# A change to a kernel

A Trainium2 kernel in raw Bass. Each change is traced through the code before it is run; then its result is given, and at the end why.

## The inputs

From the reference program:

~~~python
D_MODEL = 1024
BATCH = 1
SEQ = 512
DEPTH = 2
D_MIX = D_MODEL
DN_HEADS = 4
DN_DK = 128
DN_DV = 128
DN_CONV = 4
DN_CHUNK = 64
DN_WIDTH = DN_HEADS * DN_DV
DN_KEY_WIDTH = DN_HEADS * DN_DK
GLA_HEADS = 4
GLA_DK = 64
GLA_DV = 128
GLA_GATE_RANK = 16
GLA_TAU = 16.0
GLA_CHUNK = 16
GLA_WIDTH = GLA_HEADS * GLA_DV
GLA_KEY_WIDTH = GLA_HEADS * GLA_DK
IN_SIZES = (DN_KEY_WIDTH, DN_KEY_WIDTH, DN_WIDTH,
            DN_WIDTH,
            DN_HEADS, DN_HEADS,
            GLA_KEY_WIDTH, GLA_KEY_WIDTH, GLA_WIDTH,
            GLA_WIDTH,
            GLA_GATE_RANK)
D_IN_PROJ = 3 * 512 + 512 + 4 + 4 + 256 + 256 + 512 + 512 + 16
DEEPNORM_ALPHA = (2.0 * DEPTH) ** 0.25
DEEPNORM_BETA = (8.0 * DEPTH) ** -0.25
NORM_EPS = 1e-6
N_MIXERS = 3
BLOCK = 128
EPS = 1e-6
NEG = -1e30
SB_HEADS = 16
SB_HEAD_DIM = 64
DIL_GROUPS = ((128, 1), (512, 4), (2048, 16))
DIL_HEADS = 8
DIL_HEAD_DIM = 64
N_BUCKETS = 32
BUCKET_MAX_DIST = 2048
MLA_HEADS = 16
MLA_Q_RANK = 384
def setup_inputs(seed=0):
    out = dict(first_inputs(seed))
    for name, value in second_inputs(seed + 1).items():
        if name != "x":
            out[name + "_2"] = value
    return out
def setup_inputs(seed=0):
    import zlib
    import numpy as np
    out = dict(_drawn_inputs(seed))
    spreads = {}
    factors = {'gla_gate_b': 3.691, 'dn_norm_g': 7.785, 'gla_norm_g': 8.0}
    for name, (base, spread) in spreads.items():
        noise = np.random.default_rng([zlib.crc32(name.encode()), seed]).standard_normal(out[name].shape)
        drawn = base * np.exp(spread * noise) if base else spread * noise
        out[name] = __import__('jax').numpy.asarray(drawn.astype(out[name].dtype))
    for name, factor in factors.items():
        out[name] = (out[name] * factor).astype(out[name].dtype)
    return out
~~~

## The kernel

This version passes the check below. Parts that the changes do not touch are left out, as marked.

~~~python
import math
from collections import Counter, namedtuple
from contextlib import ExitStack, contextmanager
import numpy as np
import concourse.bass as bass
from concourse import mybir
F32 = mybir.dt.float32
F32R = mybir.dt.float32r
I32 = mybir.dt.int32
ALU = mybir.AluOpType
ACT = mybir.ActivationFunctionType
AX_X = mybir.AxisListType.X
P = 128
# ... lines 14 to 16 left out
TT = T // P
LAYERS = 2
CHUNK = 2048
NORM_EPS = 1e-6
HEADS = 4
# ... lines 22 to 30 left out
DIL_HEADS = 8
DIL_GROUPS = 3
DIL_RATES = (1, 4, 16)
ORDER = (1, 4, 4)
# ... lines 35 to 62 left out
LEVELS = (1, 2, 4, 8, 16, 32, 64)
# ... lines 64 to 71 left out
H_RESET = H_LEVEL + 2 * P * len(LEVELS)
# ... lines 73 to 79 left out
def constants():
# ... lines 81 to 94 left out
    for n, s in enumerate(LEVELS):
# ... lines 96 to 152 left out
class Stream:
    def __init__(self, k, weights, base, chunks, cols, pieces, inputs, source, ahead, ready=0):
# ... lines 155 to 158 left out
        self.weights, self.base, self.chunks, self.cols = weights, base, chunks, cols
# ... lines 160 to 163 left out
    def load(self, sp, s, between=None):
        def body(i):
            for u in range(2):
# ... lines 167 to 171 left out
                sp.dma_start(self.raw[:, u, 0:self.cols], self.weights[self.base + c]).then_inc(self.landed[u], 16)
# ... lines 173 to 180 left out
        if self.ahead is not None:
            weights, index, cols = self.ahead
            for u in range(2):
                sp.wait_ge(s.split, self.chunks - 1 + u - self.ready)
                sp.dma_start(self.raw[:, u, 0:cols], weights[index + u]).then_inc(self.next_landed[u], 16)
# ... lines 186 to 188 left out
    def high(self, act, s, c, u):
# ... lines 190 to 192 left out
        act.copy(self.whi[:, u, 0:self.cols], self.raw[:, u, 0:self.cols]).then_inc(s.high, 1)
# ... lines 194 to 198 left out
    def low(self, dve, s, c, u):
        dve.wait_ge(s.high, c + 1 - self.ready)
        dve.tensor_tensor(self.wlo[:, u, 0:self.cols], self.raw[:, u, 0:self.cols],
                          self.whi[:, u, 0:self.cols].bitcast(F32), ALU.subtract).then_inc(s.split, 1)
# ... lines 203 to 244 left out
            pe.matmul(out, a[0], w[0][:, b], start=k == 0, stop=False)
            pe.matmul(out, a[1], w[0][:, b], start=False, stop=False)
            mm = pe.matmul(out, a[0], w[1][:, b], start=False, stop=k == KD - 1)
        return mm
    def token_block(self, pe, out, u, t, b, k):
        w = [x[:, u, b * T:(b + 1) * T] for x in (self.whi, self.wlo)]
        a = [x[:, k, t * P:(t + 1) * P] for x in (self.ahi, self.alo)]
        pe.matmul(out, a[0], w[0], start=k == 0, stop=False)
        pe.matmul(out, a[1], w[0], start=False, stop=False)
        return pe.matmul(out, a[0], w[1], start=False, stop=k == KD - 1)
    def wake(self, pe):
        for _ in range(WAKE):
            pe.matmul(self.k.ps[:, 6], self.k.x[:, 0, 0:P], self.k.x[:, 1], start=True, stop=True)
    def products(self, pe, s, i, ps, freed=None, per_tile=1):
        for u in range(2):
            pe.wait_ge(s.split, 2 * i + u + 1)
            for n in range(2):
                tile = 4 * i + 2 * u + n
                if not (static(i) and i == 0):
                    pe.wait_ge(freed or s.freed, per_tile * (tile - 3))
                out = ps[:, 2 * u + n]
                self.feature_tile(pe, out, u, KD * n, KD, 0, True, True,
                                  s.in_lo if static(i) and tile == 0 else None).then_inc(s.made, 1)
    def token_products(self, pe, s, i, ps, tokens=None):
        for u in range(2):
            pe.wait_ge(s.split, 2 * i + u + 1)
            for t in range(TT):
                if u == 0:
                    pe.wait_ge(s.freed, 4 * i + t - 3)
                mm = self.token_tile(pe, ps[:, t], u, t, tokens)
                if u == 1:
                    mm.then_inc(s.made, 1)
GEMM = ("split", "in_hi", "in_lo", "high", "made", "freed")
@contextmanager
def operands(nc, k, inputs):
    with ExitStack() as stack:
        k.ahi = stack.enter_context(sbuf(nc, "inputs_high", [P, inputs, T], F32R))
        k.alo = stack.enter_context(sbuf(nc, "inputs_low", [P, inputs, T], F32R))
        yield
        k.landed, k.next_landed = k.next_landed, k.landed
def hybrid_projections(nc, k, layer, h, gla):
    ps, par, con, x = k.ps, h.par, k.con, k.x
    ident, ones, eps = con[:, K_IDENT:K_IDENT + P], con[:, K_ONES:K_ONES + P], con[:, K_EPS:K_EPS + 1]
    reset = k.hcon[:, H_RESET:H_RESET + T]
    taps = par[:, C_TAP:C_TAP + 4 * QKV].rearrange("p (w c a) -> p w c a", w=4, a=1)
    n_levels = len(LEVELS)
    n_pairs = TT * (n_levels + 1)
# ... lines 292 to 298 stand in the diff
        y = stack.enter_context(sbuf(nc, "conv", [P, 4, T], F32))
        sq = stack.enter_context(sbuf(nc, "squares", [P, 4, T], F32))
        inv = stack.enter_context(sbuf(nc, "inverse_norm", [P, 4, T], F32))
        small = stack.enter_context(sbuf(nc, "gate_rank_and_logits", [P, T], F32))
        gt = stack.enter_context(sbuf(nc, "gate_steps", [P, 8, 16], F32))
        ba = h.ba[:].rearrange("p (t c) -> p t c", t=TT)
        def b16(n):
            return gt[:, n].rearrange("p (t h) -> p t h", t=TT)
# ... lines 307 to 312 stand in the diff
        bsum = lx
        q, kk = h.gqk[:, 0:2], h.gqk[:, 2:4]
        cq = [v.rearrange("p f (t i) -> p (f t) i", i=P) for v in (bsum, kend)]
        def lower(v, n):
            return v.rearrange("p h (b i) -> p (h b) i", i=2 * LEVELS[n])[:, :, 0:LEVELS[n]]
# ... lines 318 to 324 stand in the diff
            return [j for j in range(n_pairs) if 2 + pair_place(j) // (2 * KD) == c]
        with nc.Block() as block:
            def park(sp):
                sp.wait_ge(s.new_x, KD)
                sp.dma_start(k.x_parked, x[:]).then_inc(s.parked, 16)
            @block.sync
            def _(sp):
                if layer == 0:
                    for u in range(2):
                        sp.wait_ge(k.x_landed[u], 16)
                    sp.dma_start(k.x_parked, x[:]).then_inc(s.parked, 16)
                    st.load(sp, s)
                    sp.wait_ge(k.late, 80)
                else:
                    st.load(sp, s, lambda: park(sp))
            @block.tensor
            def _(pe):
# ... lines 342 to 367 stand in the diff
                    if j >= 4:
                        pe.wait_ge(s.inv_ln, j - 3)
                    elif j == 0:
                        pe.wait_ge(s.taken, n_pairs)
                        pe.wait_ge(s.turned_read, 2)
                        pe.wait_ge(s.gcol, 1)
                    pe.matmul(ps[:, 4 + j % 4], ones, sq[:, j % 4], start=True, stop=True).then_inc(s.square_sum, 1)
                def beside(c, b):
                    if 2 <= c < first_conv:
                        for j in pairs_of(c):
                            if pair_place(j) == 2 * KD * (c - 2) + b:
                                pair(j)
                    elif c == 7 and b == 8:
                        pe.wait_ge(s.k_end, 1)
                        pe.wait_ge(s.taken, n_pairs)
                        for f in range(2):
                            for t in range(TT):
                                mm = pe.transpose(ps[:, 4 + f, t * P:(t + 1) * P], kend[:, f, t * P:(t + 1) * P], ident)
                            mm.then_inc(s.turned, 1)
                    elif c == 8 and b == 8:
                        pe.wait_ge(s.g_ready, 1)
                        pe.matmul(ps[:, 6, 0:16], k.hcon[:, H_INCL:H_INCL + P], h.g[:].rearrange("p t h -> p (t h)"),
                                  start=True, stop=True).then_inc(s.gcol_sum, 1)
                    elif c in (9, 10) and b in (5, 13):
                        sum_squares(2 * (c - 9) + b // 8)
                    elif c == 12 and b in (3, 6, 9, 12):
                        sum_squares(3 + b // 3)
                def small_rows(tiles):
                    for j in tiles:
                        if layer == 0 and j % (KD // 2) == 0:
                            pe.wait_ge(k.x_landed[j // (KD // 2)], 16)
                        part = slice(ROW_TILE * (j % ROW_TILES), ROW_TILE * (j % ROW_TILES + 1))
                        mm = pe.matmul(ps[part, 4], par[:, C_SMALL + j * N_SMALL:C_SMALL + (j + 1) * N_SMALL],
                                       x[:, j], start=j < ROW_TILES, stop=j >= KD - ROW_TILES)
                        if j == KD - 1:
                            mm.then_inc(s.small, 1)
                def logits():
                    pe.wait_ge(s.small_out, 1)
                    for f in range(2):
                        mm = pe.matmul(ps[:, 6 + f], h.w2[:, f * P:(f + 1) * P], small[:], start=True, stop=True)
                    mm.then_inc(s.logits, 1)
                if layer == 0:
                    pe.wait_ge(k.first_params, 32)
                    small_rows(range(KD))
                behind = 3
                for step in range(KD + behind):
                    if step < KD:
# ... lines 415 to 460 left out
            def _(act):
                def falls(n):
                    act.wait_ge(s.apart, 2 * n + 2)
                    act.activation(fall[:, n % 2], fall[:, n % 2], ACT.Exp, scale=1.0 / GLA_TAU).then_inc(s.falls, 1)
# ... lines 465 to 549 left out
                for slot in range(2):
                    act.copy(ks[:, slot], kk).then_inc(s.slot_filled, 1)
                    if layer:
                        falls(slot)
                        if slot == 0:
                            st.high(act, s, 3, 1)
                if layer == 0:
                    falls(0)
                    falls(1)
                    st.high(act, s, 3, 1)
                falls(2)
                gla_v(0)
                st.high(act, s, 4, 0)
                gla_v(1)
                gla_v(2)
                falls(3)
                gla_v(3)
                act.wait_ge(s.parked, 16)
                act.wait_ge(s.in_lo, KD)
                for c in range(4, first_conv):
                    st.high(act, s, c + 1, (c + 1) % 2)
                    if c == 5:
                        falls(5)
                    elif c == 6:
                        act.activation(gla.q_sum[:], bsum, ACT.Exp, scale=1.0 / GLA_TAU).then_inc(s.end_exp, 1)
                        act.wait_ge(s.end_arg, 1)
                        act.activation(kend, kend, ACT.Exp, scale=1.0 / GLA_TAU).then_inc(s.end_exp, 1)
                        act.activation(gla.f_last[:], cq[0][:, :, P - 1].rearrange("p (f t) -> p f t", f=2), ACT.Exp,
                                       scale=1.0 / GLA_TAU).then_inc(s.end_exp, 1)
                    gate(2 * c)
                    if c == 5:
                        falls(6)
                    if c == 4:
                        falls(4)
                        act.wait_ge(s.small_out, 2)
                        act.activation(b16(0), ba[:, :, 0:HEADS], ACT.Exp, scale=-1.0).then_inc(s.gate_act, 1)
                        act.activation(gt[:, 7, 0:HEADS], par[:, C_ALOG:C_ALOG + HEADS], ACT.Exp).then_inc(s.gate_act, 1)
                    gate(2 * c + 1)
                    if c == 4:
                        act.wait_ge(s.gate_dve, 1)
                        act.activation(b16(2), b16(1), ACT.Abs).then_inc(s.gate_act, 1)
                    if c == 5:
                        act.wait_ge(s.gate_act, 3)
                        act.activation(b16(3), b16(2), ACT.Exp, scale=-1.0).then_inc(s.gate_act, 1)
                        act.wait_ge(s.gate_act, 4)
                        act.activation(b16(4), b16(3), ACT.Ln, bias=con[:, K_ONE:K_ONE + 1]).then_inc(s.gate_act, 1)
                for c in range(first_conv, end_conv):
# ... lines 597 to 603 stand in the diff
                            act.wait_ge(s.turned, f + 1)
                            act.copy(gla.k_end[:, :, f], ps[:, 4 + f].rearrange("p (t d) -> p t d", t=TT)) \
                                .then_inc(s.turned_read, 1)
                    if c == 12:
                        inverse(4)
                        inverse(5)
                    tap(tile)
                    if c == 12:
                        inverse(6)
                        inverse(7)
                    tap(tile + 1)
                    if c < 11:
                        for n in range(2):
                            silu(tile + n)
                            if c < 10:
                                act.wait_ge(s.freed, tile + n + 9)
                                act.activation(x[:, tile + n], x[:, tile + n], ACT.Silu).then_inc(s.z_silu, 1)
                        for n in range(2):
                            square(tile + n)
                    elif c == 11:
                        exp_and_log(act)
                        for j in range(4):
                            inverse(j)
                for tile in range(8, QKV):
                    silu(tile)
                last_gate(6)
                last_gate(7)
            @block.vector
            def _(dve):
                def take(j):
                    n, t = j // TT, j % TT
                    dve.wait_ge(s.pair, j + 1)
                    b = pair_bank(j)
                    if n:
# ... lines 638 to 644 stand in the diff
                        dve.wait_ge(s.filled, 1)
                        dst = gla.scores[:, t].rearrange("p (y f) i -> p y f i", y=2)
                        src = ps[:, b:b + 2, 0:2 * P].rearrange("p y (f i) -> p y f i", f=2)
                        mask = ident.bitcast(I32).unsqueeze(1).unsqueeze(1).to_broadcast([P, 2, 2, P])
                    dve.copy_predicated(dst, mask, src).then_inc(s.taken, 1)
                def apart(n):
                    size = LEVELS[n]
                    low, up = (part(bsum, n) for part in (lower, upper))
# ... lines 653 to 659 stand in the diff
                    dve.wait_ge(s.tap, tile + 1)
                    for back in (1, 2, 3):
                        if back > 1:
                            dve.wait_ge(s.conv, 3 * tile + back - 1)
                        dve.scalar_tensor_tensor(y[:, tile % 4, back:], ps[:, (2 * first_conv + tile) % 4, 0:T - back], taps[:, 3 - back, tile],
                                                 y[:, tile % 4, back:], ALU.mult, ALU.add).then_inc(s.conv, 1)
                def normed(j):
                    dve.wait_ge(s.inv_norm, j + 1)
                    dve.tensor_tensor(h.qkv[:, j], h.qkv[:, j], inv[:, j % 4], ALU.mult).then_inc(s.normed, 1)
                if layer == 0:
                    dve.memset(gla.scores[:], 0.0).then_inc(s.filled, 1)
                    st.low(dve, s, 0, 0)
                    st.input_low(dve, s, 0, KD // 2)
                    st.low(dve, s, 1, 1)
                    st.input_low(dve, s, KD // 2, KD)
                    dve.wait_ge(k.late, 80)
                else:
                    for j in range(KD):
                        if j >= 3:
                            dve.wait_ge(s.left_over, j - 2)
                        dve.tensor_tensor(x[:, j], x[:, j], k.norm[:, 1], ALU.mult).then_inc(s.scaled_x, 1)
                        if j + 3 < KD:
                            dve.tensor_tensor(x[:, j + 3], x[:, j + 3], k.norm[:, 0], ALU.subtract).then_inc(s.left_over, 1)
                        if j >= 1:
                            dve.wait_ge(s.new_x, j)
                            st.input_low(dve, s, j - 1, j)
                        if j == 2:
                            st.low(dve, s, 1, 1)
                    dve.wait_ge(s.new_x, KD)
                    st.input_low(dve, s, KD - 1, KD)
                    dve.memset(gla.scores[:], 0.0).then_inc(s.filled, 1)
                dve.wait_ge(s.act_step, 5)
                dve.scalar_tensor_tensor(lx, lx, 0.0, la, ALU.min, ALU.subtract).then_inc(s.log_f, 1)
                dve.wait_ge(s.log_f, 1)
                for f in range(2):
                    dve.tensor_tensor_scan(bsum[:, f], reset, lx[:, f], 0.0, ALU.mult, ALU.add).then_inc(s.sums, 1)
                if layer:
                    st.low(dve, s, 2, 0)
                dve.wait_ge(s.sums, 2)
                apart(0)
                apart(1)
                if layer == 0:
                    st.low(dve, s, 2, 0)
                for c in range(2, first_conv):
                    if c != 3:
                        st.low(dve, s, c + 1, (c + 1) % 2)
                    if c == 4:
                        dve.wait_ge(s.small_out, 2)
                        dtb = par[:, C_DTB:C_DTB + HEADS].unsqueeze(1).to_broadcast([P, TT, HEADS])
                        dve.tensor_tensor(b16(1), ba[:, :, HEADS:], dtb, ALU.add).then_inc(s.gate_dve, 1)
                    elif c == 6:
                        dve.wait_ge(s.gate_act, 1)
                        dve.tensor_scalar(b16(5), b16(0), 1.0, None, ALU.add).then_inc(s.gate_dve, 1)
                        dve.wait_ge(s.gate_dve, 2)
                        dve.reciprocal(h.beta[:], b16(5)).then_inc(s.gate_dve, 1)
                        dve.wait_ge(s.gate_act, 5)
                        dve.scalar_tensor_tensor(b16(6), b16(1), 0.0, b16(4), ALU.max, ALU.add).then_inc(s.gate_dve, 1)
                        dve.wait_ge(s.gate_dve, 4)
                        rate = gt[:, 7, 0:HEADS].unsqueeze(1).to_broadcast([P, TT, HEADS])
                        dve.scalar_tensor_tensor(h.g[:], b16(6), -1.0, rate, ALU.mult, ALU.mult).then_inc(s.g_ready, 1)
                    for j in pairs_of(c):
                        take(j)
                        if j == 7:
                            st.low(dve, s, 4, 0)
# ... lines 724 to 730 stand in the diff
                            dve.wait_ge(s.end_exp, 2)
                            dve.tensor_tensor(kend, kend, kk, ALU.mult).then_inc(s.k_end, 1)
                dve.tensor_tensor(gla.q_sum[:], gla.q_sum[:], q, ALU.mult).then_inc(s.end_arg, 1)
                for c in range(first_conv, end_conv):
                    tile = 2 * (c - first_conv)
                    st.low(dve, s, c + 1, (c + 1) % 2)
                    if c == 12:
                        normed(4)
                        normed(5)
                    conv(tile)
                    if c == 12:
                        normed(6)
                        normed(7)
                    conv(tile + 1)
                    if c == 8:
                        dve.wait_ge(s.gcol_sum, 1)
                        dve.tensor_copy(h.gcol[:], ps[:, 6, 0:16].rearrange("p (t h) -> p t h", t=TT)).then_inc(s.gcol, 1)
                    if c == 11:
                        for j in range(4):
# ... lines 750 to 755 stand in the diff
                    if n < 2:
# ... lines 757 to 766 stand in the diff
    ps, par, con = k.ps, h.par, k.con
    ident, incl = con[:, K_IDENT:K_IDENT + P], k.hcon[:, H_INCL:H_INCL + P]
    q, kk, v = h.qkv[:, 0:4], h.qkv[:, 4:8], h.qkv[:, 8:12]
    with ExitStack() as stack, phase(
            nc, "row", "row_exp", "diff", "row_read", "decay", "masked", "kb", "scaled", "turned", "turned_read",
            "last_arg", "last_exp", "pair", "pair_read", "coupled") as s:
        def sb(name, shape):
            return stack.enter_context(sbuf(nc, name, shape, F32))
        beta, g, gcol = h.beta, h.g, h.gcol
        erow, kb = [k.raw[:, u].rearrange("p (h i) -> p h i", h=HEADS) for u in range(2)]
        decay = a.inv_t
        coupling = v.rearrange("p t (h i) -> p t h i", h=HEADS)
        last = sb("to_last", [P, 2, HEADS, TT])
        with nc.Block() as block:
            @block.scalar
            def _(act):
                def turned(n):
                    hd = n % HEADS
                    act.wait_ge(s.turned, n + 1)
                    for t in range(TT):
                        col = beta[:, t, hd:hd + 1] if n < HEADS else last[:, 1, hd, t:t + 1]
                        dst = a.vb if n < HEADS else a.kdec
                        ins = act.activation(dst[:, t, hd], ps[:, 6 + n % 2, t * P:(t + 1) * P], ACT.Copy, scale=col)
                    ins.then_inc(s.turned_read, 1)
                exp_and_log(act)
                for n in range(HEADS + 1):
                    if n < HEADS:
                        act.wait_ge(s.row, 2 * n + 1)
                        act.activation(erow[:, n], ps[:, (2 * n) % 4], ACT.Exp).then_inc(s.row_exp, 1)
                    if n >= 1:
                        act.wait_ge(s.diff, 4 * n)
                        act.activation(decay[:, :, n - 1], decay[:, :, n - 1], ACT.Exp).then_inc(s.decay, 1)
                    if n < HEADS:
                        turned(n)
                act.wait_ge(s.last_arg, HEADS)
                act.activation(last[:, 1], last[:, 0], ACT.Exp).then_inc(s.last_exp, 1)
                act.wait_ge(s.last_exp, 1)
                for n in range(HEADS, 2 * HEADS):
                    turned(n)
            @block.vector
            def _(dve):
                for n in range(HEADS):
                    row = ps[:, (2 * n) % 4].rearrange("p (t i) -> p t i", t=TT)
                    dve.wait_ge(s.row_exp, n + 1)
                    for t in range(TT):
                        dve.tensor_scalar(decay[:, t, n], row[:, t], gcol[:, t, n:n + 1], 0.0,
                                          ALU.subtract, ALU.min).then_inc(s.diff, 1)
# ... lines 814 to 817 left out
                    dve.tensor_tensor(a.kbg[:, n], kb[:, n], erow[:, n], ALU.mult).then_inc(s.scaled, 1)
                for n in range(2 * TT):
                    t = n % TT
                    dve.wait_ge(s.pair, n + 1)
# ... lines 822 to 826 left out
            def _(pool):
# ... lines 828 to 831 left out
                for n in range(HEADS):
                    pool.wait_ge(s.row_exp, n + 1)
                    pool.tensor_tensor(a.qg[:, n], q[:, n], erow[:, n], ALU.mult).then_inc(s.scaled, 1)
                    pool.tensor_copy(a.elast[:, n], erow[:, n].rearrange("p (t i) -> p t i", t=TT)[:, :, P - 1]) \
                        .then_inc(s.scaled, 1)
# ... lines 837 to 842 left out
            def _(pe):
# ... lines 844 to 852 left out
                def turn(n):
                    src = v if n < HEADS else kk
                    if n >= 2:
                        pe.wait_ge(s.turned_read, n - 1)
                    for t in range(TT):
                        mm = pe.transpose(ps[:, 6 + n % 2, t * P:(t + 1) * P],
                                          src[:, n % HEADS, t * P:(t + 1) * P], ident)
# ... lines 860 to 873 left out
                for n in range(2 * TT):
                    cols = slice((n % TT) * P, (n % TT + 1) * P)
                    if n >= 2:
                        pe.wait_ge(s.pair_read, n - 1)
                    for hd in range(HEADS):
                        mm = pe.matmul(ps[:, n % 2, hd * P:(hd + 1) * P], kk[:, hd, cols],
                                       (kb if n < TT else q)[:, hd, cols], start=True, stop=True)
                    mm.then_inc(s.pair, 1)
                    if n in (1, 3):
                        turn(HEADS + 2 + n // 2)
def solve(nc, k, layer, h, a):
    ps, con = k.ps, k.con
    ident = con[:, K_IDENT:K_IDENT + P]
    n_levels = len(LEVELS)
    last = n_levels - 1
    mid = last - 1
    half, quarter = P // 2, P // 4
    first_step, steps, behind = TT, TT * n_levels, 2
    with ExitStack() as stack, phase(
# ... lines 893 to 897 left out
        def lower(v, n):
            return v.rearrange("p h (b i) -> p (h b) i", i=2 * LEVELS[n])[:, :, 0:LEVELS[n]]
        def upper(v, n):
            return v.rearrange("p h (b i) -> p (h b) i", i=2 * LEVELS[n])[:, :, LEVELS[n]:]
        def corners():
            return [slice(half * r, half * r + half) for r in range(2)]
        def halves(r):
            return slice(half * r, half * r + quarter), slice(half * r + quarter, half * (r + 1))
# ... lines 906 to 909 left out
        with nc.Block() as block:
# ... lines 911 to 988 left out
            def _(dve):
# ... lines 990 to 994 left out
                def update(n, t):
# ... lines 996 to 1006 left out
                    else:
                        xl = lower(x[:, t], n)
                        dve.tensor_tensor(xl, xl, lower(both_bank(t, 0), n), ALU.subtract).then_inc(s.inv, 1)
                        xu, new = upper(xt[:, t], n), upper(both_bank(t, 1), n)
# ... lines 1011 to 1025 left out
def scans(nc, k, h, a, gla, squares):
    ps = k.ps
    with ExitStack() as stack, phase(nc, "zero", "carried", "rest", "solved", "values", "out", "out_copy", "added", "state",
# ... lines 1029 to 1035 left out
        with nc.Block() as block:
            @block.tensor
            def _(pe):
                def gla_adds(t):
                    for hd in range(HEADS):
                        mm = pe.matmul(bank(4 + 2 * (t % 2))[:, hd], gla.k_end[:, t, hd // 2],
                                       h.gv[:, t, hd * P:(hd + 1) * P], start=True, stop=True)
                    mm.then_inc(s.gla_added, 1)
                def gla_outputs(t, heads, last):
                    cols = slice(t * P, (t + 1) * P)
                    for hd in heads:
                        out = bank(5 + 2 * (t % 2))[:, hd]
                        if t:
                            pe.matmul(out, gst[:, hd], gla.q_sum[:, hd // 2, cols], start=True, stop=False)
# ... lines 1050 to 1052 left out
                for t in range(TT):
                    cols = slice(t * P, (t + 1) * P)
                    st = states[t % 2]
                    if t:
                        pe.wait_ge(s.state, HEADS * (t - 1) + 1)
                        for hd in range(HEADS):
                            mm = pe.matmul(bank(0)[:, hd], a.kbg[:, hd, cols], st[:, hd], start=True, stop=True)
# ... lines 1060 to 1081 left out
                    for hd in range(HEADS):
                        if t:
                            pe.matmul(bank(3)[:, hd], st[:, hd], a.qg[:, hd, cols], start=True, stop=False)
# ... lines 1085 to 1090 left out
            def _(dve):
# ... lines 1092 to 1107 left out
                def gla_state(t, heads):
                    for hd in heads:
                        rows = slice(64 * (hd % 2), 64 * (hd % 2) + 64)
                        dve.scalar_tensor_tensor(gst[rows, hd], gst[rows, hd], gla.f_last[rows, hd // 2, t:t + 1],
                                                 bank(4 + 2 * (t % 2))[rows, hd], ALU.mult, ALU.add) \
# ... lines 1113 to 1117 left out
                for y in range(2):
                    rows = slice(64 * y, 64 * y + 64)
                    dve.tensor_copy(gst.rearrange("p (f y) i -> p y f i", y=2)[rows, y],
                                    bank(4).rearrange("p (f y) i -> p y f i", y=2)[rows, y]).then_inc(s.gla_state, 1)
# ... lines 1122 to 1139 left out
                for mixer in range(2):
                    heads, cols = slice(mixer * HEADS, (mixer + 1) * HEADS), slice(end * P, (end + 1) * P)
                    dve.wait_ge(copied(mixer), end + 1)
                    dve.tensor_tensor(squares[mixer][:, :, cols], h.qkv[:, heads, cols], h.qkv[:, heads, cols],
# ... lines 1144 to 1160 left out
            def _(pool):
                for t in range(end):
                    for mixer in range(2):
                        heads, cols = slice(mixer * HEADS, (mixer + 1) * HEADS), slice(t * P, (t + 1) * P)
                        pool.wait_ge(copied(mixer), t + 1)
                        pool.tensor_tensor(squares[mixer][:, :, cols], h.qkv[:, heads, cols], h.qkv[:, heads, cols],
                                           ALU.mult).then_inc(s.squared, 1)
def gate_outputs(dve, s, k, h, t, mixers, copied=None):
    for mixer in mixers:
        gain = C_GLG if mixer else C_DNG
        heads, cols = slice(mixer * HEADS, (mixer + 1) * HEADS), slice(t * P, (t + 1) * P)
        if copied is not None:
            dve.wait_ge(copied(mixer), t + 1)
        dve.scalar_tensor_tensor(k.x[:, heads, cols], h.qkv[:, heads, cols], h.par[:, gain:gain + 1],
                                 k.x[:, heads, cols], ALU.mult, ALU.mult).then_inc(s.gated, 1)
def norms_and_output(nc, k, layer, h, squares):
    ps, con, par, x = k.ps, k.con, h.par, k.x
# ... lines 1178 to 1181 left out
    with operands(nc, k, KD), ExitStack() as stack, phase(
# ... lines 1183 to 1185 left out
        before = stack.enter_context(sbuf(nc, "residual_back", [P, KD, T], F32))
# ... lines 1187 to 1191 left out
        def strip(hd):
            return slice(ROW_TILE * hd, ROW_TILE * (hd + 1))
        with nc.Block() as block:
# ... lines 1195 to 1199 left out
            def _(pe):
                def sums(mixer):
# ... lines 1202 to 1213 left out
                sums(0)
                sums(1)
# ... lines 1216 to 1363 left out
    ps = k.ps
# ... lines 1365 to 1421 left out
def hybrid_layer(nc, k, layer):
    with ExitStack() as stack:
# ... lines 1424 to 1430 left out
        with ExitStack() as inner:
            def sb2(name, shape):
                return inner.enter_context(sbuf(nc, name, shape, F32))
            gla = named(scores=sb2("gla_scores", [P, TT, HEADS, P]), q_sum=sb2("q_sum", [P, 2, T]),
                        f_last=sb2("f_last", [P, 2, TT]), k_end=sb2("k_end", [P, TT, 2, P]))
# ... lines 1436 to 1462 left out
def rms_norm(nc, k, m, gain, store):
    ps, x = k.ps, k.x
    ident = k.con[:, K_IDENT:K_IDENT + P]
    by_pool, by_tensor, by_vector = (0, 2, 4, 5), (1, 3, 6), (7,)
    with phase(nc, "scaled", "scaled_in_bank", "summed", "done", "done_act", "done_pool", "stored") as s:
        with nc.Block() as block:
# ... lines 1469 to 1476 left out
            def _(pe):
                for n, j in enumerate(by_tensor):
                    pe.matmul(ps[:, n], ident, x[:, j], start=True, stop=False)
                for n, j in enumerate(by_tensor):
                    pe.wait_ge(s.scaled, j + 1)
# ... lines 1482 to 1490 left out
            def _(dve):
                for j in range(KD):
# ... lines 1493 to 1498 left out
                    else:
                        dve.scalar_tensor_tensor(m[:, j], m[:, j], g, ps[:, 6], ALU.mult, ALU.mult).then_inc(s.scaled, 1)
            @block.gpsimd
            def _(pool):
                for j in by_pool:
                    pool.wait_ge(s.scaled, j + 1)
                    pool.tensor_tensor(x[:, j], x[:, j], m[:, j], ALU.add).then_inc(s.done_pool, 1)
def stick_projections(nc, k, squares, qk, v):
    ps, con, x = k.ps, k.con, k.x
# ... lines 1508 to 1641 left out
def stick_attention(nc, k, qk, v, out):
    ps, con = k.ps, k.con
# ... lines 1644 to 1648 left out
    earlier = (((0, 0, P, 2 * P),),
               ((0, P, 3 * P, P), (0, 0, P, 2 * P)),
               ((1, 0, 3 * P, P), (0, P, 3 * P, 2 * P), (0, 0, P, 3 * P)))
    with ExitStack() as stack, phase(nc, "z", "capped", "exp", "log", "softplus", "masked", "high", "low", "sums", "weights",
# ... lines 1653 to 1664 left out
        with nc.Block() as block:
            @block.sync
            def _(sp):
                for g, w in enumerate(BIAS_WIDTH):
                    rows = bass.AP(k.bias_rows.tensor, g * DIL_HEADS * 384, [[384, DIL_HEADS], [0, P], [1, w]])
                    sp.dma_start(k.bias_by_row[g], rows).then_inc(s.bias_repeated, 16)
                sp.wait_ge(s.bias_repeated, 16 * DIL_GROUPS)
            @block.tensor
            def _(pe):
                def scores(u):
# ... lines 1675 to 1677 left out
                    for m, (jt, first, end) in enumerate(blocks[n]):
                        for y in range(2):
                            rows = slice(64 * y, 64 * y + 64)
                            mm = pe.matmul(zbank(u)[:, y, first:end], qk[rows, 8 + p, jt * P:(jt + 1) * P],
                                           qk[rows, p, jt * P:], start=m == 0, stop=False, skip_group_check=True)
                    mm.then_inc(s.z, 1)
                def sums(u):
# ... lines 1685 to 1701 left out
                    mm.then_inc(s.sums, 1)
# ... lines 1703 to 1717 left out
                for u in range(n_units + 1):
                    if u < n_units:
                        sums(u)
# ... lines 1721 to 1766 left out
            def _(act):
# ... lines 1768 to 1773 left out
                def weights(u):
                    n = units[u][1]
                    act.wait_ge(s.sums, u + 1)
# ... lines 1777 to 1786 left out
            def _(pool):
# ... lines 1788 to 1792 left out
                for u in range(n_units + 1):
                    if u < n_units:
# ... lines 1795 to 1797 left out
                        if n < 2 and p >= 2:
                            pool.wait_ge(s.sums, per * (p - 1))
                        elif n == 2 and p:
                            pool.wait_ge(s.sums, per * p)
# ... lines 1802 to 1806 left out
def feed_forward(nc, k, layer, m, ahead):
    ps, con, x = k.ps, k.con, k.x
# ... lines 1809 to 1821 left out
        at = C_GAIN + (4 * layer + which) * KD + j
        return k.second[:, at:at + 1]
    with operands(nc, k, KD), ExitStack() as stack, phase(
            nc, "split", "high", "made", "freed", "in_hi", "in_lo", "x_sum", "x_ln", "inv_x", "scaled",
# ... lines 1826 to 1838 left out
        def load(sp, c):
            if c > 2:
                sp.wait_ge(s.split, c - 2)
            if c >= chunks:
                weights, index, cols = ahead
                sp.dma_start(raw[:, c % 2, 0:cols], weights[index + c - chunks]).then_inc(k.next_landed[c % 2], 16)
# ... lines 1845 to 1850 left out
        def high(act, c):
# ... lines 1852 to 1857 left out
            cols = CHUNK if is_up(c) else down_cols
# ... lines 1859 to 1861 left out
            act.copy(whi[:, c % 2, 0:cols], raw[:, c % 2, 0:cols]).then_inc(s.high, 1)
        def low(dve, c):
# ... lines 1864 to 1870 left out
            cols = CHUNK if is_up(c) else down_cols
            dve.wait_ge(s.high, c)
            dve.tensor_tensor(wlo[:, c % 2, 0:cols], raw[:, c % 2, 0:cols], whi[:, c % 2, 0:cols].bitcast(F32),
# ... lines 1874 to 1881 left out
        with nc.Block() as block:
# ... lines 1883 to 2011 left out
            def _(dve):
# ... lines 2013 to 2016 left out
                for j in range(KD):
                    dve.scalar_tensor_tensor(m[:, j], m[:, j], gain(1, j), k.norm[:, 0], ALU.mult, ALU.mult) \
                        .then_inc(s.scaled, 1)
                    if j >= 1:
                        in_low(j - 1)
                    dve.wait_ge(s.scaled, j + 1)
# ... lines 2023 to 2102 left out
def unit_scores(pe, out, q, kk, unit):
    g, t, h0, heads, keys = unit
    for hd in range(h0, h0 + heads):
        rows = slice(64 * (hd % 2), 64 * (hd % 2) + 64)
        at = (hd - h0) // 2 * keys * P
        mm = pe.matmul(out[:, hd % 2, at:at + keys * P], q[rows, g, t, hd // 2],
                       kk[rows, g, t + 1 - keys:t + 1, hd // 2], start=True, stop=True)
# ... lines 2110 to 2119 left out
def dilated_projections(nc, k, m, inv, squares, q, kk, v, tables, spare, stats):
    ps, con, x = k.ps, k.con, k.x
# ... lines 2122 to 2134 left out
    with operands(nc, k, KD), ExitStack() as stack, phase(
            nc, *GEMM, "v_freed", "x_sum", "inv_ln", "inv_x", "scaled", "new_x", "square", "added",
# ... lines 2137 to 2146 left out
        with nc.Block() as block:
# ... lines 2148 to 2165 left out
            def _(pe):
# ... lines 2167 to 2172 left out
                def beside(slot):
                    for n in units_at(slot):
# ... lines 2175 to 2180 left out
                    if slot == CLASSED_SLOT:
# ... lines 2182 to 2269 left out
            def _(dve):
# ... lines 2271 to 2274 left out
                def evacuate(tile):
                    g, of_q, f = tile // 8, tile % 8 < 4, tile % 4
                    dst = (q if of_q else kk)[:, g, :, f]
                    src, scale = [x.rearrange("p (t i) -> p t i", t=TT) if g == 0 else by_class(x, ORDER[g])
                                  for x in (bank(tile), inv)]
                    dve.wait_ge(s.made, tile + 1)
                    if of_q:
                        dve.scalar_tensor_tensor(dst, src, 64 ** -0.5, scale, ALU.mult, ALU.mult).then_inc(s.freed, 1)
                    else:
                        dve.tensor_tensor(dst, src, scale, ALU.mult).then_inc(s.freed, 1)
                for j in range(KD):
                    dve.scalar_tensor_tensor(m[:, j], m[:, j], gain(3, j), k.norm[:, 0], ALU.mult, ALU.mult) \
                        .then_inc(s.scaled, 1)
                    if j >= 1:
                        in_low(j - 1)
                    dve.wait_ge(s.scaled, j + 1)
# ... lines 2291 to 2296 left out
                def biased(slot):
                    for n in units_at(slot):
# ... lines 2299 to 2363 left out
def dilated_output(nc, k, q, kk, v, spare, out, ahead):
    ps, con = k.ps, k.con
# ... lines 2366 to 2368 left out
    with operands(nc, k, TT), ExitStack() as stack, phase(
# ... lines 2370 to 2383 left out
        with nc.Block() as block:
# ... lines 2385 to 2389 left out
            def _(pe):
# ... lines 2391 to 2417 left out
                for t in range(TT):
                    rows = slice(32 * t, 32 * t + 32)
                    for c in range(4):
                        mm = pe.matmul(ps[:, t, 0:DIL_HEADS], spread[rows, c], w.e[rows, 0, c], start=c == 0, stop=c == 3)
# ... lines 2422 to 2518 left out
def start(nc, k, x_t, w_stream, layer_params, gate_w2, second_params, rel_bias, bucket_onehot, consts):
# ... lines 2520 to 2522 left out
    k.bias_rows = nc.dram_tensor("bias_rows", (DIL_GROUPS, DIL_HEADS, 384), F32, kind="Internal").ap()
    with ExitStack() as stack, phase(nc, "biases", "ones", "rows", "copied") as s:
        rb = stack.enter_context(sbuf(nc, "bias_by_bucket", [N_BUCKETS + 1, DIL_GROUPS * DIL_HEADS], F32))
        onehot = stack.enter_context(sbuf(nc, "bucket_onehot", [N_BUCKETS + 1, DIL_GROUPS, 384], F32))
        rows = k.first_rows
        with nc.Block() as block:
            @block.sync
            def _(sp):
# ... lines 2531 to 2543 left out
                sp.dma_start(k.bias_rows.rearrange("g h c -> h g c"), rows[:]).then_inc(k.late, 16)
            @block.tensor
            def _(pe):
                pe.wait_ge(s.biases, 32)
                pe.wait_ge(s.ones, 1)
                for g in range(DIL_GROUPS):
                    pe.matmul(k.ps[0:DIL_HEADS, g, 0:384], rb[:, g * DIL_HEADS:(g + 1) * DIL_HEADS], onehot[:, g],
                              start=True, stop=True).then_inc(s.rows, 1)
            @block.vector
            def _(dve):
                dve.memset(rb[N_BUCKETS:N_BUCKETS + 1], 1.0).then_inc(s.ones, 1)
                for g in range(DIL_GROUPS):
                    dve.wait_ge(s.rows, g + 1)
                    dve.tensor_copy(rows[:, g], k.ps[0:DIL_HEADS, g, 0:384]).then_inc(s.copied, 1)
# ... lines 2558 to 2571 left out
        k.ps = stack.enter_context(nc.psum_tensor("psum", [P, 8, T], F32))
# ... lines 2573 to 2602 left out
    at = np.cumsum([0, 1536, 512, 8, 512, 512, 512, 16])
# ... lines 2604 to 2642 left out
~~~

## The check

Each version is built for the chip and then run in the instruction-level simulator with its race detector on. The run must end, and the outputs must be finite and agree with the reference within bounds. A version can fail by a data race, a semaphore race, a deadlock, NaN or inf, wrong values, a read of memory that it has not written, or a refusal by the build. The simulator fills memory that was never written with NaN and refuses most reads of bytes that still belong to an earlier tile.

## Change 1, to the kernel above

~~~diff
--- before.py
+++ after.py
@@ -292,7 +292,7 @@
     first_conv, end_conv = PROJ_CHUNKS - 1 - QKV // 2, PROJ_CHUNKS - 1
     with operands(nc, k, KD), ExitStack() as stack, phase(
             nc, *GEMM, "parked", "tap", "conv", "silu", "small", "small_out", "logits", "small_turned", "act_step", "log_f",
-            "sums", "filled", "slot_filled", "apart", "falls", "scaled", "pair", "taken", "end_arg", "end_exp", "k_end",
+            "sums", "filled", "slot_filled", "apart", "falls", "scaled", "zeroed", "pair", "taken", "end_arg", "end_exp", "k_end",
             "turned", "turned_read", "square", "square_sum", "inv_ln", "inv_norm", "normed", "z_silu", "gate_act", "gate_dve",
             "g_ready", "gcol_sum", "gcol", "left_over", "scaled_x", "new_x",
             landed=k.landed if layer else [*k.landed, *k.x_landed, k.first_params, k.late]) as s:
@@ -307,6 +307,7 @@
         st = Stream(k, k.w_stream, layer * HYBRID_CHUNKS, PROJ_CHUNKS, CHUNK, 2, KD, x,
                     None, 1 if layer else 0)
         fall, qs, ks = [h.qkv[:, 4 * n:4 * n + 4].rearrange("p (s f) i -> p s f i", s=2) for n in range(3)]
+        apart_q = qs.rearrange("p s f (t y i) -> p s (f t) y i", t=TT, y=2)
         kend = h.qkv[:, 2:4]
         lx = gla.k_end[:].rearrange("p t f d -> p (t f d)").rearrange("p (f i) -> p f i", f=2)
         la = gla.q_sum[:]
@@ -318,7 +319,9 @@
         def upper(v, n):
             return v.rearrange("p h (b i) -> p (h b) i", i=2 * LEVELS[n])[:, :, LEVELS[n]:]
         def pair_bank(j):
-            return 4 + 2 * (j % 2)
+            return 4 + (2 * (j % 2) if j < TT else j % 4)
+        def taken_by(j):
+            return j - 1 if j <= TT else max(j - 3, 3 if j == TT + 1 else 0, 4 if j == TT + 2 else 0)
         def pair_place(j):
             return 2 + (5 * j) // 2
         def pairs_of(c):
@@ -342,26 +345,27 @@
                 def pair(j):
                     n, t = j // TT, j % TT
                     if n:
-                        pe.wait_ge(s.scaled, 2 * n)
+                        pe.wait_ge(s.scaled, 3 * n)
+                        if j < 2 * TT:
+                            pe.wait_ge(s.zeroed, 2)
                     else:
                         pe.wait_ge(s.freed, TT)
                     if j >= 2:
-                        pe.wait_ge(s.taken, j - 1)
+                        pe.wait_ge(s.taken, taken_by(j))
                     else:
                         pe.wait_ge(s.act_step, 2)
                         pe.wait_ge(s.small_out, 2)
                     cols = slice(t * P, (t + 1) * P)
-                    for hd in range(HEADS):
-                        rows = slice(64 * (hd % 2), 64 * (hd % 2) + 64)
-                        if n:
-                            ka, qa, wide = ks[:, (n - 1) % 2], qs[:, (n - 1) % 2], P // 2
-                            moving = qa[rows, hd // 2, cols].rearrange("p (b i) -> p b i", i=2 * LEVELS[n - 1])
-                            moving = moving[:, :, LEVELS[n - 1]:]
-                        else:
-                            ka, moving, wide = kk, q[rows, hd // 2, cols], P
-                        f = hd // 2
-                        mm = pe.matmul(ps[:, pair_bank(j) + hd % 2, f * wide:(f + 1) * wide], ka[rows, f, cols], moving,
-                                       start=True, stop=True)
+                    if n:
+                        out = ps[:, pair_bank(j), 0:2 * P].rearrange("p (y f i) -> p f y i", y=2, f=2)
+                        for f in range(2):
+                            mm = pe.matmul(out[:, f], ks[:, (n - 1) % 2, f, cols], apart_q[:, (n - 1) % 2, f * TT + t],
+                                           start=True, stop=True)
+                    else:
+                        for hd in range(HEADS):
+                            rows, f = slice(64 * (hd % 2), 64 * (hd % 2) + 64), hd // 2
+                            mm = pe.matmul(ps[:, pair_bank(j) + hd % 2, f * P:(f + 1) * P], kk[rows, f, cols],
+                                           q[rows, f, cols], start=True, stop=True)
                     mm.then_inc(s.pair, 1)
                 def sum_squares(j):
                     pe.wait_ge(s.square, j + 1)
@@ -597,7 +601,7 @@
                     tile = 2 * (c - first_conv)
                     st.high(act, s, c + 1, (c + 1) % 2)
                     if c == 7:
-                        act.wait_ge(s.scaled, 2 * n_levels)
+                        act.wait_ge(s.scaled, 3 * n_levels)
                         act.wait_ge(s.pair, n_pairs)
                         act.wait_ge(s.end_exp, 3)
                         for f in range(2):
@@ -638,7 +642,7 @@
                         dve.wait_ge(s.taken, j - TT + 1)
                         size = LEVELS[n - 1]
                         dst = gla.scores[:, t].rearrange("p (y f) (b i) -> p y (f b) i", y=2, i=2 * size)[:, :, :, size:]
-                        src = ps[:, b:b + 2, 0:P].rearrange("p y (c i) -> p y c i", i=size)
+                        src = ps[:, b, 0:2 * P].rearrange("p (y c i) -> p y c i", y=2, i=size)
                         mask = level_mask_of(k.hcon, n - 1, 2).bitcast(I32).rearrange("p (c i) -> p c i", i=2 * size)
                         mask = mask[:, :, size:].unsqueeze(1).to_broadcast([P, 2, P // size, size])
                     else:
@@ -653,7 +657,7 @@
                     fl, fu = (part(fall[:, n % 2], n) for part in (lower, upper))
                     middle = low[:, :, size - 1:size].to_broadcast([P, T // size, size])
                     if n >= 2:
-                        dve.wait_ge(s.scaled, 2 * n - 2)
+                        dve.wait_ge(s.scaled, 3 * n - 3)
                     dve.tensor_tensor(fl, middle, low, ALU.subtract).then_inc(s.apart, 1)
                     dve.tensor_tensor(fu, up, middle, ALU.subtract).then_inc(s.apart, 1)
                 def conv(tile):
@@ -724,7 +728,7 @@
                         if j % TT == 0 and TT <= j < TT * (n_levels - 1):
                             apart(j // TT + 1)
                         elif j == 25:
-                            dve.wait_ge(s.scaled, 2 * (n_levels - 1))
+                            dve.wait_ge(s.scaled, 3 * (n_levels - 1))
                             dve.tensor_tensor(cq[1], cq[0][:, :, P - 1:P].to_broadcast([P, 8, P]), cq[0],
                                               ALU.subtract).then_inc(s.end_arg, 1)
                         elif j == 30:
@@ -750,6 +754,9 @@
                             normed(j)
             @block.gpsimd
             def _(pool):
+                def later_queries(v, n):
+                    size = LEVELS[n]
+                    return v.rearrange("p f (t b i) -> p (f t) b i", t=TT, i=2 * size)[:, :, :, size:]
                 def scale(n):
                     slot = n % 2
                     pool.wait_ge(s.falls, n + 1)
@@ -757,10 +764,16 @@
                         pool.wait_ge(s.slot_filled, n + 1)
                     else:
                         pool.wait_ge(s.pair, 4 * n)
-                    pool.tensor_tensor(upper(qs[:, slot], n), upper(q, n), upper(fall[:, slot], n), ALU.mult) \
-                        .then_inc(s.scaled, 1)
+                    for y in range(2):
+                        rows = slice(64 * y, 64 * y + 64)
+                        here = apart_q[rows, slot, :, y].rearrange("p g (b i) -> p g b i", i=LEVELS[n])
+                        pool.tensor_tensor(here, later_queries(q, n)[rows], later_queries(fall[:, slot], n)[rows],
+                                           ALU.mult).then_inc(s.scaled, 1)
                     pool.tensor_tensor(lower(ks[:, slot], n), lower(kk, n), lower(fall[:, slot], n), ALU.mult) \
                         .then_inc(s.scaled, 1)
+                for y in range(2):
+                    rows = slice(64 * y, 64 * y + 64)
+                    pool.memset(apart_q[rows, :, :, 1 - y], 0.0).then_inc(s.zeroed, 1)
                 for n in range(n_levels):
                     scale(n)
 def delta_gates(nc, k, h, a):
~~~

### Trace

1. The diff, hunk by hunk.
- Hunk 1: new semaphore `zeroed`.
- Hunk 2: `apart_q`, a view of `qs` (`h.qkv[:, 4:8]`), shape [P, 2 slots, 8 (f t), 2 y, 64].
- Hunk 3: `pair_bank(j)` becomes `4 + j % 4` for j >= 4; new `taken_by(j)`.
- Hunk 4: `pair(j)` waits `scaled >= 3n`, `zeroed >= 2` for j in 4..7, `taken >= taken_by(j)`; for n >= 1 two full-height matmuls into one bank.
- Hunk 5: ACT waits `scaled >= 21`.
- Hunk 6: `take` reads `ps[:, b, 0:256]` of one bank.
- Hunks 7, 8: DVE waits on `scaled` become `3n - 3` and 18.
- Hunks 9, 10: Pool `scale(n)` writes `apart_q` in two row halves, three increments per level; two memsets at the head of the Pool stream increment `zeroed`.

Numbers: T = 512, TT = 4, n_levels = 7, n_pairs = 32. `c == 7` is the first trip of `range(first_conv, end_conv)` that holds the turned reads, and `range(4, first_conv)` has a branch `c == 6`, so first_conv = 7. `pair_place(31)` = 79, 2 + 79 // 16 = 6 with KD = 8, consistent.

2. Counts of `scaled`. Level n ends at 3(n+1). `pair` of level n needs `scale(n-1)`: 3n. `apart(n)` rewrites `fall[:, n % 2]` after `scale(n-2)`, which ends at 3(n-1) = 3n - 3. At j = 25 DVE writes `kend = h.qkv[:, 2:4]`, fall slot 1, last read by `scale(5)`, ending at 18. ACT waits 21, all of them. All waits lie on level boundaries. Can increments of the next level fill a boundary count? `scale(n+1)` is queued behind the three instructions of `scale(n)`, and the old code's waits were level boundaries too; what matters here is that only Pool increments `scaled` in this phase, so no second engine contributes.

3. PSUM banks. Pairs 0, 2 use banks 4-5, pairs 1, 3 banks 6-7; `take(j)` increments `taken` to j+1.
- j = 2, 3: waits 1, 2: takes 0 and 1 done, the previous users.
- j = 4, bank 4: waits 3, take(2) done.
- j = 5, bank 5: max(2, 3) = 3, take(2) done.
- j = 6, bank 6: max(3, 4) = 4, take(3) done.
- j = 7, bank 7: 4, take(3) done.
- j = 8, bank 4: 5, take(4) done. j = 31, bank 7: 28, take(27) done.
Each write follows the last read of its bank, and takes that may overlap it use other banks. Later users of banks 4-7 wait `s.taken >= n_pairs`.

4. Deadlock? PE `pair(4)` waits `scaled >= 3`, which needs `falls >= 1` and `slot_filled >= 1` as before; `zeroed` has no wait ahead of it. `scale(n)` for n >= 2 waits `pair >= 4n`, the pairs up to level n-1 whose waits need only `scale(n-2)`. The `taken` waits are no larger than the old j-1. No cycle forms.

5. Shapes. `out[:, f]` is [P, 2, 64] at offsets y*128 + f*64; the moving operand `apart_q[:, slot, f*4+t]` is [P, 2, 64], 128 columns; stationary `ks[:, slot, f, cols]` is [128, 128]. All float32, output inside one bank. Both matmuls have `start=True, stop=True` on disjoint columns; the second clears bits, not data, and nothing accumulates. `take`: `src` is [P, 2, 128/size, size], `dst` has (f b) = 2 * 64/size = 128/size, matching. Pool: `here` is (g, b, i) = (8, 64/size, size), equal to `later_queries(...)[rows]`, three free dims. All Pool operands are SBUF and start on the same partition, 0 or 64. Whether the builder accepts the strided matmul output is not decided by printed lines.

6. Values. Rows 0-63 of column block y = 0 hold head 2f's scaled queries and rows 64-127 hold zero, so the contraction over 128 rows yields head 2f only; y = 1 mirrors it. The zero rows multiply `ks`, fully written by `act.copy(ks[:, slot], kk)` and finite. Every byte of `apart_q` is written: diagonal blocks by `scale`, off blocks by the memsets `apart_q[rows, :, :, 1 - y]`, both slots. The order (t, b, i) matches the old moving order (b, i) within tile t.

7. Memsets against their Pool neighbours. Memset y = 0 writes rows 0-63, block 1; `scale` writes rows 0-63, block 0. The bytes are disjoint, so no wait is needed. The two `scale` instructions read different partitions of `q` and `fall`, both written on other engines and guarded by `falls`.

8. Memsets against PE. Slot 0 is first read at j = 4 under `zeroed >= 2`; slot 1 at j = 8, issued on PE behind that wait. Closed by `pe.wait_ge(s.zeroed, 2)`.

9. Memsets against later writers of `h.qkv[:, 4:8]`. The conv-stage `silu` writes on ACT follow `act.wait_ge(s.pair, n_pairs)` at c = 7, and `pair(4..7)` waited `zeroed`, so the chain runs memset, `zeroed`, PE, `pair`, ACT. `normed(4..7)` on DVE follows the takes and `inv_norm`. The body of `silu` is left out.

10. Memsets against earlier users of these bytes. The memsets carry no wait, so they run at block start, whereas the old first Pool write came after `falls >= 1`. Does anything in this block touch `h.qkv[:, 4:8]` early? The printed early code uses `lx` (`gla.k_end`), `la` (`gla.q_sum`), `fall`, `ks`, `small`, `x`, and the ACT fill loop copies only `ks`. ACT lines 465-549 and PE lines 415-460 are left out, so a temporary in those bytes cannot be checked. The previous block's use of the same SBUF ends at the block boundary; the allocation of `h.qkv` is left out, and the helper `phase` is not printed.

11. Was the lower half of `qs` ever needed? The old code read only `upper` columns; the new layout overwrites the entire slot and `take` uses only upper destination columns. No stale read results. WAR on slot reuse: `scale(2)` rewrites slot 0 after `pair >= 8`, when pairs 4-7 that read it have completed.

12. Weighing. Semaphore counts, banks, shapes and values agree on every printed line, and one more semaphore is small growth. The riskiest new access is PE's full-height read of `apart_q`, including the zero blocks, closed by `pe.wait_ge(s.zeroed, 2)` and `pe.wait_ge(s.scaled, 3 * n)`. Remaining possibilities are the unwaited memsets meeting an unprinted early access (a data race) or a builder refusal of a strided operand; neither is shown. The version is expected to pass.

Verdict before the run: it passes the check (chance of passing: 77 in 100).

### Result

The version failed with a data race.

~~~text
RaceCondition: Serialization hazard (Pool instruction with Q7 core 0 reading SBUF partitions 64-79 then Pool instruction with Q7 core 4 reading SBUF partitions 64-79): the earlier instruction is Pool instruction #9 and engine Pool is only synchronized with Pool instructions through #4 when the current instruction issues; two Q7 cores both reading, or both writing, the same 16 SBUF partitions at the same time can corrupt data and hang the Pool engine (seen on trn2 hardware). Make the Pool engine wait for the earlier instruction's completion before it issues the current one.
Earlier instruction:
I-1596 :  PL TensorTensor out=[dt.float32@qkv_1_set+395328:[[6144, 64], [128, 8], [1, 64]]] in=[dt.float32@gla_qk_1_set+131073:[[2048, 64], [2, 512]], dt.float32@qkv_1_set+393217:[[6144, 64], [2, 512]]] op=AluOpType.mult  update:S[scaled_2]++1
Current instruction:
I-1597 :  PL TensorTensor out=[dt.float32@qkv_1_set+4096:[[6144, 128], [2, 512]]] in=[dt.float32@gla_qk_1_set+1024:[[2048, 128], [2, 512]], dt.float32@qkv_1_set:[[6144, 128], [2, 512]]] op=AluOpType.mult  update:S[scaled_2]++1
~~~

## Trying a fix

The Pool reads partitions 64-79 with core 0 in I-1596, Pool #9, and with core 4 in I-1597, while it is synchronized only through #4. I-1596 is `scale(0)`'s y = 1 product: its operands start at partition 64, and cores are counted from there. I-1597 is the full-height `lower(ks...)` product. The change set this off with `rows = slice(64 * y, 64 * y + 64)`. The same slip stands at two more places: the y = 1 memset before the first full-height write, and each full-height product before the next level's y = 1 product, since `pair >= 4 * n` covers only `scale(n - 2)`. Disjoint bytes do not help. The Pool must wait at all three turns, on counts that it already raises: `zeroed` 2, `scaled` 3n + 2 and `scaled` 3n.

~~~diff
--- before.py
+++ after.py
@@ -761,4 +761,6 @@
                     slot = n % 2
                     pool.wait_ge(s.falls, n + 1)
+                    if n:
+                        pool.wait_ge(s.scaled, 3 * n)
                     if n < 2:
                         pool.wait_ge(s.slot_filled, n + 1)
@@ -770,4 +772,5 @@
                         pool.tensor_tensor(here, later_queries(q, n)[rows], later_queries(fall[:, slot], n)[rows],
                                            ALU.mult).then_inc(s.scaled, 1)
+                    pool.wait_ge(s.scaled, 3 * n + 2)
                     pool.tensor_tensor(lower(ks[:, slot], n), lower(kk, n), lower(fall[:, slot], n), ALU.mult) \
                         .then_inc(s.scaled, 1)
@@ -775,4 +778,5 @@
                     rows = slice(64 * y, 64 * y + 64)
                     pool.memset(apart_q[rows, :, :, 1 - y], 0.0).then_inc(s.zeroed, 1)
+                pool.wait_ge(s.zeroed, 2)
                 for n in range(n_levels):
                     scale(n)
~~~

Every switch between operands starting at partition 64 and full-height operands now waits for the earlier instruction. The y = 0 product keeps the full-height core mapping, and y = 1 after y = 0 gives each core new partitions, so neither needs a wait. Each new count is reached by instructions already issued on the Pool, so no deadlock arises, and totals stay 21 and 2. What remains is a hidden fault, most likely an unprinted early use of `h.qkv[:, 4:8]`. Chance of passing: 86 in 100.

The patched version passed the check.

The run confirms that the three waits suffice for the check; the patched version was not run on a chip. The patch cures the fault and keeps the layout. No run tested a wait alone. "The Pool must wait at all three turns" asks for more than the order needs. The y = 1 product of `scale(0)` runs on the same cores as the y = 1 memset and behind it, so the new wait for `scaled` 2 already puts that memset before the first full-height write, and `pool.wait_ge(s.zeroed, 2)` is a spare wait. `pool.wait_ge(s.scaled, 3 * n)` stands before the y = 0 product, which needs none, so it gives up that product's overlap with the previous `ks` product. "`pair >= 4 * n`" applies from level 2; level 1 waits on `slot_filled`.

## Why change 1 failed

The rule is that two Q7 cores must not both read, or both write, the same 16 SBUF partitions at once, whatever the bytes. The message states it, and it places partitions 64-79 of an instruction that starts at partition 64 on core 0.

Before the change both products of `scale(n)` started at partition 0, so no second core shared a partition.

The Trainium skill's "GPSIMD Engine Reference" confirms that consecutive Pool instructions are no barrier between cores. Whether the cores meet on a chip depends on timing.

The trace in hindsight. Step 7 went wrong by stopping short: "The two `scale` instructions read different partitions of `q` and `fall`" is true of the two query products, but `scale(n)` holds three Pool instructions. The `ks` product that follows them was never compared with the rows 64-127 product.

The step also argued "The bytes are disjoint, so no wait is needed". That conclusion holds for the pair it names, since both instructions start at partition 0, but the reason assumes that Pool hazards go by bytes and that a partition keeps its core. The memset of rows 64-127 was not compared with the first `ks` product either. Step 5 noted starts of "0 or 64" and treated them only as a legality question. The printed sign was `rows = slice(64 * y, 64 * y + 64)` on Pool beside 128-partition instructions, with no wait between them that covers the earlier one's completion.

The semaphore and bank numbers of steps 2 to 4 recount correctly. Step 12's residual worry, memsets meeting an unprinted early access, was not the cause: the patched version still issues both memsets with no wait ahead of them. Its list of remaining possibilities left out Pool against Pool, and the access it called riskiest, PE's read of `apart_q`, was not the one that failed.

To carry over. When a change leaves Pool compute instructions with different start partitions near each other, compare by the partitions touched, reads included and not by bytes, every pair whose later instruction is not ordered after the earlier one's completion. A wait on some other count, such as `falls`, does not by itself give that order. Where two instructions with different starts both read, or both write, the same partitions, the later one must be ordered after the earlier one's completion, by a wait on its semaphore, by a wait that already implies it, or by an explicit drain.
